# A change to a kernel

A Trainium2 kernel in Tile. Each change is traced through the code before it is run; then its result is given, and at the end why.

## The reference

~~~python
import jax, jax.numpy as jnp
from jax import lax
import numpy as np
D_MODEL = 2048
BATCH = 1
SEQ = 256
DEPTH = 1
D_A = D_MODEL
HGRN_HEAD_DIM = 128
N_HGRN_HEADS = D_A // HGRN_HEAD_DIM
D_B = D_MODEL
CONV_GROUP_DIM = 128
N_CONV_GROUPS = D_B // CONV_GROUP_DIM
CONV_WIDTH = 3
D_MIX = D_A + D_B
CHUNK = 64
PLE_DIM = 256
EPS = 1e-6
IN_SIZES = (D_A, D_A, D_A, D_A, D_A, D_B, D_B, D_B, D_B)
D_IN_TOTAL = sum(IN_SIZES)
IN_SPLITS = tuple(int(s) for s in np.cumsum(IN_SIZES)[:-1])
kernel_name = 'hymba_hgrn2_shortconv_bidir_encoder'
def _rmsnorm(x, w):
    xf = x.astype(jnp.float32)
    xf = xf * lax.rsqrt(jnp.mean(xf * xf, axis=-1, keepdims=True) + EPS)
    return (xf * w.astype(jnp.float32)).astype(x.dtype)
def _head_rmsnorm(o, w):
    b, s, _ = o.shape
    of = o.astype(jnp.float32).reshape(b, s, N_HGRN_HEADS, HGRN_HEAD_DIM)
    of = of * lax.rsqrt(jnp.mean(of * of, axis=-1, keepdims=True) + EPS)
    return (of.reshape(b, s, D_A) * w.astype(jnp.float32)).astype(o.dtype)
def _to_chunks(t):
    b, s, _ = t.shape
    return t.reshape(b, s // CHUNK, CHUNK, N_HGRN_HEADS, HGRN_HEAD_DIM).transpose(0, 3, 1, 2, 4)
def _from_chunks(t):
    b, h, n, c, d = t.shape
    return t.transpose(0, 2, 3, 1, 4).reshape(b, n * c, h * d)
def _gla_chunked(q, k, v, log_f):
    b = jnp.cumsum(log_f, axis=-2)
    b_mid = b[..., CHUNK // 2 - 1:CHUNK // 2, :]
    b_last = b[..., -1:, :]
    q_rel = q * jnp.exp(b - b_mid)
    k_rel = k * jnp.exp(b_mid - b)
    scores = jnp.einsum('bhntk,bhnsk->bhnts', q_rel, k_rel)
    mask = jnp.tril(jnp.ones((CHUNK, CHUNK), dtype=bool))
    scores = jnp.where(mask, scores, 0.0)
    o_intra = jnp.einsum('bhnts,bhnsv->bhntv', scores, v)
    q_in = q * jnp.exp(b)
    k_st = k * jnp.exp(b_last - b)
    kv = jnp.einsum('bhnsk,bhnsv->bhnkv', k_st, v)
    decay = jnp.exp(b_last[..., 0, :])
    def step(state, inp):
        d_n, kv_n = inp
        return d_n[..., None] * state + kv_n, state
    bsz, h = q.shape[0], q.shape[1]
    s0 = jnp.zeros((bsz, h, HGRN_HEAD_DIM, HGRN_HEAD_DIM), q.dtype)
    _, s_prev = lax.scan(step, s0, (jnp.moveaxis(decay, 2, 0), jnp.moveaxis(kv, 2, 0)))
    s_prev = jnp.moveaxis(s_prev, 0, 2)
    o_inter = jnp.einsum('bhntk,bhnkv->bhntv', q_in, s_prev)
    return o_intra + o_inter
def _hgrn2_direction(q, v, f_logit, lb, reverse):
    f = lb + (1.0 - lb) * jax.nn.sigmoid(f_logit)
    log_f = jnp.log(f)
    k = 1.0 - f
    if reverse:
        q, v, k, log_f = (jnp.flip(t, axis=1) for t in (q, v, k, log_f))
    o = _from_chunks(_gla_chunked(_to_chunks(q), _to_chunks(k), _to_chunks(v), _to_chunks(log_f)))
    if reverse:
        o = jnp.flip(o, axis=1)
    return o
def _hgrn2_bidirectional(q, v, f_fwd, f_bwd, lb):
    dt = q.dtype
    q32, v32 = q.astype(jnp.float32), v.astype(jnp.float32)
    o = (_hgrn2_direction(q32, v32, f_fwd.astype(jnp.float32), lb[0], False)
         + _hgrn2_direction(q32, v32, f_bwd.astype(jnp.float32), lb[1], True))
    return o.astype(dt)
def _short_conv(u, w):
    pad = CONV_WIDTH // 2
    return lax.conv_general_dilated(
        u, w[:, None, :].astype(u.dtype), window_strides=(1,), padding=((pad, pad),),
        dimension_numbers=('NWC', 'WIO', 'NWC'), feature_group_count=D_B)
def setup_inputs(seed: int = 0) -> dict:
    key = jax.random.key(seed)
    ks = jax.random.split(key, 13)
    nrm = jax.random.normal
    return {
        'x': nrm(ks[0], (BATCH, SEQ, D_MODEL), jnp.float32),
        'p': nrm(ks[1], (DEPTH, BATCH, SEQ, PLE_DIM), jnp.float32),
        'norm_w': 1.0 + 0.02 * nrm(ks[2], (DEPTH, D_MODEL), jnp.float32),
        'w_in': nrm(ks[3], (DEPTH, D_MODEL, D_IN_TOTAL), jnp.float32) * D_MODEL ** -0.5,
        'lb_theta': 0.1 * nrm(ks[4], (2, DEPTH + 1, D_A), jnp.float32),
        'hgrn_norm_w': 1.0 + 0.02 * nrm(ks[5], (DEPTH, D_A), jnp.float32),
        'conv_w': nrm(ks[6], (DEPTH, CONV_WIDTH, D_B), jnp.float32) * CONV_WIDTH ** -0.5,
        'conv_norm_w': 1.0 + 0.02 * nrm(ks[7], (DEPTH, D_B), jnp.float32),
        'w_out': nrm(ks[8], (DEPTH, D_MIX, D_MODEL), jnp.float32) * D_MIX ** -0.5,
        'w_ple': nrm(ks[9], (DEPTH, PLE_DIM, D_MODEL), jnp.float32) * PLE_DIM ** -0.5,
        'w_ple_gate': nrm(ks[10], (DEPTH, D_MODEL, D_MODEL), jnp.float32) * D_MODEL ** -0.5,
        'final_norm_w': 1.0 + 0.02 * nrm(ks[11], (D_MODEL,), jnp.float32),
    }
def reference(x, p, norm_w, w_in, lb_theta, hgrn_norm_w, conv_w, conv_norm_w,
              w_out, w_ple, w_ple_gate, final_norm_w):
    h = x
    lb_all = jnp.cumsum(jax.nn.softmax(lb_theta.astype(jnp.float32), axis=1), axis=1)
    for i in range(DEPTH):
        hn = _rmsnorm(h, norm_w[i])
        proj = hn @ w_in[i]
        q, v, f_fwd, f_bwd, z_a, b_gate, c_gate, h_b, z_b = jnp.split(proj, IN_SPLITS, axis=-1)
        o_a = _hgrn2_bidirectional(jax.nn.silu(q), v, f_fwd, f_bwd, lb_all[:, i])
        o_a = _head_rmsnorm(o_a, hgrn_norm_w[i]) * jax.nn.silu(z_a)
        y_b = b_gate * _short_conv(c_gate * h_b, conv_w[i])
        o_b = _rmsnorm(y_b, conv_norm_w[i]) * jax.nn.silu(z_b)
        h = h + jnp.concatenate([o_a, o_b], axis=-1) @ w_out[i]
        gate = jax.nn.sigmoid(h @ w_ple_gate[i])
        h = h + (p[i] @ w_ple[i]) * gate
    return _rmsnorm(h, final_norm_w)
_drawn_inputs = setup_inputs
def setup_inputs(seed=0):
    import zlib
    import numpy as np
    out = dict(_drawn_inputs(seed))
    spreads = {}
    factors = {'norm_w': 3.346,
     'lb_theta': 8.0,
     'hgrn_norm_w': 8.0,
     'conv_norm_w': 8.0,
     'final_norm_w': 2.913}
    for name, (base, spread) in spreads.items():
        noise = np.random.default_rng([zlib.crc32(name.encode()), seed]).standard_normal(out[name].shape)
        drawn = base * np.exp(spread * noise) if base else spread * noise
        out[name] = __import__('jax').numpy.asarray(drawn.astype(out[name].dtype))
    for name, factor in factors.items():
        out[name] = (out[name] * factor).astype(out[name].dtype)
    return out
~~~

## The kernel

This version passes the check below.

~~~python
from contextlib import ExitStack
import concourse.bass as bass
import concourse.tile as tile
from concourse import mybir
from concourse.masks import make_identity
from concourse._compat import with_exitstack
F32 = mybir.dt.float32
F32R = mybir.dt.float32r
U32 = mybir.dt.uint32
AF = mybir.ActivationFunctionType
ALU = mybir.AluOpType
PSUM = bass.MemoryType.PSUM
P = 128
D = 2048
T = 256
NKT = D // P
NH = 16
CH = 64
EPS = 1e-6
C_Q, C_V, C_FF, C_FB, C_ZA, C_BG, C_CG, C_HB, C_ZB = (D * i for i in range(9))
class Stream:
    def __init__(self, nc, rawp, splp, ahead):
        self.nc, self.rawp, self.splp, self.ahead = nc, rawp, splp, ahead
        self.todo = []
        self.raw = None
        self.where = []
        self.n_parts = 0
        self.parts = []
    def add(self, src, k, n, pieces=1, before=None):
        i = len(self.todo)
        self.todo.append((src, k, n, pieces, before))
        ids = [self.n_parts + h for h in range(k * n // 1024)]
        self.where += [(i, h) for h in range(len(ids))]
        self.n_parts += len(ids)
        return ids
    def ensure(self, upto):
        nc = self.nc
        while len(self.parts) <= min(upto, self.n_parts - 1):
            i = len(self.parts)
            j, h = self.where[i]
            src, k, n, pieces, before = self.todo[j]
            if h == 0:
                self.raw = self.rawp.tile([P, 2048], F32, tag="raw", name=f"raw{j}")
                dst = self.raw[:, : k * n].rearrange("p (k n) -> p k n", n=n)
                srcv = src.rearrange("(k p) n -> p k n", p=P)
                for q in range(pieces):
                    ks = slice(q * k // pieces, (q + 1) * k // pieces)
                    if before is not None:
                        before(q)
                    nc.sync.dma_start(dst[:, ks], srcv[:, ks])
            half = self.raw[:, h * 1024 : (h + 1) * 1024].rearrange("p (k n) -> p k n", n=n)
            part = self.splp.tile([P, 2048], F32R, tag="spl", name=f"spl{i}")
            v = part.rearrange("p (k s n) -> p k s n", s=2, n=n)
            nc.scalar.copy(out=v[:, :, 0, :], in_=half)
            nc.vector.tensor_tensor(out=v[:, :, 1, :], in0=half, in1=v[:, :, 0, :], op=ALU.subtract)
            self.parts.append(v)
    def get(self, i):
        self.ensure(i + self.ahead)
        return self.parts[i]
@with_exitstack
def tile_hymba_encoder(
    ctx: ExitStack,
    tc: tile.TileContext,
    x: bass.AP,
    p: bass.AP,
    norm_w: bass.AP,
    w_in: bass.AP,
    lb_theta: bass.AP,
    hgrn_norm_w: bass.AP,
    conv_w: bass.AP,
    conv_norm_w: bass.AP,
    w_out: bass.AP,
    w_ple: bass.AP,
    w_ple_gate: bass.AP,
    final_norm_w: bass.AP,
    out: bass.AP,
):
    nc = tc.nc
    act, dve, pool, pe = nc.scalar, nc.vector, nc.gpsimd, nc.tensor
    const = ctx.enter_context(tc.tile_pool(name="const", bufs=1))
    rawp = ctx.enter_context(tc.tile_pool(name="rawp", bufs=3))
    splp = ctx.enter_context(tc.tile_pool(name="splp", bufs=5))
    xsp = ctx.enter_context(tc.tile_pool(name="xsp", bufs=1))
    psg = ctx.enter_context(tc.tile_pool(name="psg", bufs=4, space=PSUM))
    psm = ctx.enter_context(tc.tile_pool(name="psm", bufs=1, space=PSUM))
    x2 = x[0].rearrange("(m p) d -> p m d", p=P)
    out2 = out[0].rearrange("(m p) d -> p m d", p=P)
    xctx = ExitStack()
    xp = xctx.enter_context(tc.tile_pool(name="xp", bufs=1, side="right"))
    xr = xp.tile([P, 2, D], F32, name="xr")
    def load_x(c):
        nc.sync.dma_start(xr[:, :, c * 512 : (c + 1) * 512], x2[:, :, c * 512 : (c + 1) * 512])
    nwr = const.tile([32, P], F32, name="nwr")
    dve.memset(nwr, 0.0)
    load_x(0)
    nc.scalar.dma_start(nwr[0:16], norm_w.rearrange("o (c p) -> (o c) p", p=P))
    ident = const.tile([P, P], F32, name="ident")
    make_identity(nc, ident)
    epst = const.tile([P, 1], F32, name="epst")
    pool.memset(epst, EPS)
    ones = const.tile([P, 1], F32, name="ones")
    pool.memset(ones, 1.0)
    vrow = const.tile([P, 2, P], F32, name="vrow")
    pool.memset(vrow, 0.0)
    nc.gpsimd.dma_start(vrow[16:32, 0, :], hgrn_norm_w.rearrange("o (c p) -> (o c) p", p=P))
    nc.gpsimd.dma_start(vrow[32:48, 0, :], conv_norm_w.rearrange("o (c p) -> (o c) p", p=P))
    nc.gpsimd.dma_start(vrow[48:96, 0, :], conv_w.rearrange("o j (c p) -> (o j c) p", p=P))
    nc.gpsimd.dma_start(vrow[0:64, 1, :], lb_theta.rearrange("d j (c p) -> (d j c) p", p=P))
    nps = psm.tile([P, 512], F32, tag="o", name="nps")
    nw = const.tile([P, 32], F32, name="nw")
    pe.transpose(nps[:, :32], nwr, ident[0:32, 0:32])
    dve.tensor_copy(nw, nps[:, :32])
    vcol = const.tile([P, 2, P], F32, name="vcol")
    hgw = vcol[:, 0, 16:32]
    cnw = vcol[:, 0, 32:48]
    cvw = vcol[:, 0, 48:96]
    th = vcol[:, 1, 0:64].rearrange("p (d j c) -> p d j c", d=2, j=2)
    mx = const.tile([P, 2, 16], F32, name="mx")
    et = const.tile([P, 2, 2, 16], F32, name="et")
    esum = const.tile([P, 2, 16], F32, name="esum")
    lb = const.tile([P, 2, 16], F32, name="lb")
    oml = const.tile([P, 2, 16], F32, name="oml")
    noml = const.tile([P, 2, 16], F32, name="noml")
    def vectors():
        vps = psm.tile([P, 512], F32, tag="o", name="vps")
        for j in range(2):
            pe.transpose(vps[:, j * P : (j + 1) * P], vrow[:, j, :], ident)
        dve.tensor_copy(vcol.rearrange("p a b -> p (a b)"), vps[:, :256])
        dve.tensor_tensor(out=mx, in0=th[:, :, 0, :], in1=th[:, :, 1, :], op=ALU.max)
        for j in range(2):
            dve.tensor_tensor(out=et[:, :, j, :], in0=th[:, :, j, :], in1=mx, op=ALU.subtract)
        act.activation(et.rearrange("p a b c -> p (a b c)"), et.rearrange("p a b c -> p (a b c)"), AF.Exp)
        dve.tensor_tensor(out=esum, in0=et[:, :, 0, :], in1=et[:, :, 1, :], op=ALU.add)
        dve.reciprocal(out=esum, in_=esum)
        dve.tensor_tensor(out=lb, in0=et[:, :, 0, :], in1=esum, op=ALU.mult)
        dve.tensor_scalar(lb, lb, 2.0**-63, None, op0=ALU.max)
        dve.tensor_tensor(out=oml, in0=et[:, :, 1, :], in1=esum, op=ALU.mult)
        dve.tensor_scalar(noml, oml, -1.0, None, op0=ALU.mult)
    smask = const.tile([P, T], F32, name="smask")
    pool.memset(smask, 1.0)
    pool.memset(smask.rearrange("p (c t) -> p c t", t=CH)[:, :, 0:1], 0.0)
    tri = const.tile([P, 4, P], F32, name="tri")
    pool.memset(tri, 1.0)
    for j in range(4):
        sgn = 1 if j < 2 else -1
        pool.affine_select(
            out=tri[:, j, :], in_=tri[:, j, :], compare_op=ALU.is_ge, fill=0.0, base=0,
            pattern=[[sgn, P]], channel_multiplier=-sgn,
        )
    scm = [const.tile([P, 4, P], F32, name=f"scm{j}") for j in range(2)]
    for t in scm:
        pool.memset(t, 0.0)
    scps = psm.tile([P, 4, P], F32, tag="sc", name="scps")
    dve.memset(scps, 0.0)
    ws = Stream(nc, rawp, splp, 3)
    def add_block256(c0):
        ids = []
        for h in range(2):
            before = None
            if not ws.todo:
                before = lambda q: load_x(1) if q else None
            elif len(ws.todo) == 1:
                before = lambda q: load_x(2 + q)
            ids += ws.add(
                w_in[0, h * 1024 : (h + 1) * 1024, c0 : c0 + 256], 8, 256, 2 if before else 1, before
            )
        return ids
    def add_block512(w, nk, c0):
        ids = []
        for h in range(nk // 4):
            ids += ws.add(w[h * 512 : (h + 1) * 512, c0 : c0 + 512], 4, 512)
        return ids
    blocks = {}
    for i in range(8):
        for c in (C_FF, C_FB, C_Q, C_ZA, C_V):
            blocks[c, i] = add_block256(c + 256 * i)
    for i in range(8):
        for c in (C_CG, C_HB, C_BG, C_ZB):
            blocks[c, i] = add_block256(c + 256 * i)
    oblocks = [add_block512(w_out[0], 32, 512 * j) for j in range(4)]
    gblocks, pblocks = [], []
    for j in range(4):
        pblocks.append(ws.add(w_ple[0, :, 512 * j : 512 * (j + 1)], 2, 512))
        gblocks.append(add_block512(w_ple_gate[0], 16, 512 * j))
    pend = []
    now = [0]
    def at(dt, fn):
        pend.append((now[0] + dt, len(pend), fn))
    def tick():
        now[0] += 1
        due = sorted(e for e in pend if e[0] <= now[0])
        for e in due:
            pend.remove(e)
        for e in due:
            e[2]()
    xs = xsp.tile([P, NKT, 2, T], F32R, tag="act", name="xs")
    def x_chunk(c):
        for kk in (2 * c, 2 * c + 1):
            tp = psm.tile([P, 2, T], F32, tag=("tr", "kv")[kk % 2], name=f"xt{kk}")
            for k in range(2):
                kt = 2 * kk + k
                for m in range(2):
                    pe.transpose(tp[:, k, m * P : (m + 1) * P], xr[:, m, kt * P : (kt + 1) * P], ident)
            for k in range(2):
                kt = 2 * kk + k
                act.activation(xs[:, kt, 0, :], tp[:, k, :], AF.Copy, scale=nw[:, kt : kt + 1])
                dve.scalar_tensor_tensor(
                    out=xs[:, kt, 1, :], in0=tp[:, k, :], scalar=nw[:, kt : kt + 1],
                    in1=xs[:, kt, 0, :], op0=ALU.mult, op1=ALU.subtract,
                )
    rx = const.tile([P, 2], F32, name="rx")
    rbc = const.tile([P, T], F32, name="rbc")
    rbc2 = const.tile([P, T], F32, name="rbc2")
    def x_norms():
        ss8 = const.tile([P, 2, 4], F32, name="ss8")
        junk = xp.tile([P, 512], F32, name="xjunk")
        junk2 = xp.tile([P, 512], F32, name="xjunk2")
        for c in range(4):
            cs = slice(c * 512, (c + 1) * 512)
            act.activation(junk, xr[:, 0, cs], AF.Square, accum_out=ss8[:, 0, c : c + 1])
            dve.scalar_tensor_tensor(
                out=junk2, in0=xr[:, 1, cs], scalar=1.0, in1=xr[:, 1, cs], op0=ALU.mult, op1=ALU.mult,
                accum_out=ss8[:, 1, c : c + 1],
            )
        dve.tensor_reduce(out=rx, in_=ss8, op=ALU.add, axis=mybir.AxisListType.X)
        act.activation(rx, rx, AF.Sqrt, bias=epst, scale=1.0 / D)
        dve.reciprocal(out=rx, in_=rx)
        rps = psm.tile([P, 512], F32, tag="o", name="rps")
        for m in range(2):
            rw = xp.tile([P, P], F32, name=f"rw{m}")
            dve.tensor_copy(rw, rx[:, m : m + 1].broadcast_to([P, P]))
            pe.matmul(rps[:, m * P : (m + 1) * P], lhsT=rw, rhs=ident, start=True, stop=True)
        dve.tensor_copy(rbc, rps[:, :T])
        dve.tensor_tensor(out=rbc2, in0=rbc, in1=rbc, op=ALU.mult)
    def gemm_in(c, i, token_major):
        acc = [psg.tile([P, 2, T], F32, tag="g", name=f"a{c}_{i}_{m}") for m in range(2)]
        ids = blocks[c, i]
        for g in range(4):
            if (c, i) == (C_FF, 0):
                x_chunk(g)
            w = ws.get(ids[g])
            for k in range(4):
                kt = 4 * g + k
                for m in range(2):
                    a = acc[m].rearrange("p a b -> p (a b)")
                    if token_major:
                        lh, ll = xs[:, kt, 0, m * P : (m + 1) * P], xs[:, kt, 1, m * P : (m + 1) * P]
                        rf, rh = w[:, k, :, :].rearrange("p s n -> p (s n)"), w[:, k, 0, :]
                    else:
                        lh, ll = w[:, k, 0, m * P : (m + 1) * P], w[:, k, 1, m * P : (m + 1) * P]
                        rf, rh = xs[:, kt, :, :].rearrange("p s n -> p (s n)"), xs[:, kt, 0, :]
                    if kt == 0:
                        pe.matmul(a, lhsT=lh, rhs=rf, start=True, stop=False)
                        pe.matmul(a[:, :T], lhsT=ll, rhs=rh, start=False, stop=False)
                    else:
                        pe.matmul(a[:, :T], lhsT=ll, rhs=rh, start=False, stop=False)
                        pe.matmul(a, lhsT=lh, rhs=rf, start=False, stop=(kt == NKT - 1))
                tick()
        return acc
    def evac(acc, dst, tmpp, token_major=False):
        for m in range(2):
            r = tmpp.tile([P, T], F32, tag="r", name="r", bufs=3)
            if token_major:
                act.activation(r, acc[m][:, 1, :], AF.Copy, scale=rx[:, m : m + 1])
                dve.scalar_tensor_tensor(
                    out=dst(m), in0=acc[m][:, 0, :], scalar=rx[:, m : m + 1], in1=r, op0=ALU.mult, op1=ALU.add
                )
            else:
                act.copy(out=r, in_=acc[m][:, 1, :])
                dve.tensor_tensor(out=dst(m), in0=acc[m][:, 0, :], in1=r, op=ALU.add)
    def by_norms(t, r, n):
        pool.tensor_tensor(out=t, in0=t, in1=r.unsqueeze(1).broadcast_to([P, n, T]), op=ALU.mult)
    def c64(t):
        return t.rearrange("p h (c t) -> p h c t", t=CH)
    def finish_pair(i, ogz, ss):
        rs = ap_.tile([P, 4], F32, tag="rs", name=f"rs{i}", bufs=2)
        act.activation(rs, ss, AF.Sqrt, bias=epst, scale=1.0 / P)
        dve.reciprocal(out=rs, in_=rs)
        for m in range(2):
            for h in range(2):
                dve.tensor_scalar(
                    ogz[:, m, h, :], ogz[:, m, h, :], rs[:, 2 * m + h : 2 * m + h + 1], None, op0=ALU.mult
                )
        def s5(h):
            hd = 2 * i + h
            tp = psm.tile([P, 512], F32, tag="tr", name=f"ogt{hd}")
            for m in range(2):
                pe.transpose(tp[:, m * P : (m + 1) * P], ogz[:, m, h, :], ident)
            act.activation(mixa[:, hd, 0, :], tp[:, :T], AF.Copy, scale=hgw[:, hd : hd + 1])
            dve.scalar_tensor_tensor(
                out=mixa[:, hd, 1, :], in0=tp[:, :T], scalar=hgw[:, hd : hd + 1],
                in1=mixa[:, hd, 0, :], op0=ALU.mult, op1=ALU.subtract,
            )
        for h in range(2):
            at(16 + 8 * h, lambda h=h: s5(h))
    last_pair = [None]
    gx = const.tile([P, 2, 2, 5], F32, name="gx")
    pool.memset(gx, 0.0)
    def mix_pair(i, xf, qt, zt, vt):
        by_norms(xf.rearrange("p a b t -> p (a b) t"), rbc, 4)
        by_norms(qt, rbc, 2)
        act.activation(xf.rearrange("p a b c -> p (a b c)"), xf.rearrange("p a b c -> p (a b c)"), AF.Sigmoid)
        for n, t in (("q", qt), ("z", zt)):
            sg = ap_.tile([P, 2, T], F32, tag="sg", name=f"s{n}{i}")
            act.activation(sg, t, AF.Sigmoid)
            pool.tensor_tensor(out=t, in0=t, in1=sg, op=ALU.mult)
        lf = ap_.tile([P, 2, 2, T], F32, tag="lf", name=f"lf{i}")
        for d in range(2):
            for h in range(2):
                hd = 2 * i + h
                act.activation(
                    lf[:, d, h, :], xf[:, d, h, :], AF.Ln,
                    bias=lb[:, d, hd : hd + 1], scale=oml[:, d, hd : hd + 1],
                )
                dve.tensor_scalar(
                    xf[:, d, h, :], xf[:, d, h, :], noml[:, d, hd : hd + 1], oml[:, d, hd : hd + 1],
                    op0=ALU.mult, op1=ALU.add,
                )
        if last_pair[0] is not None:
            last_pair[0]()
        pf = ap_.tile([P, 2, 2, T], F32, tag="pf", name=f"pf{i}")
        dd = ap_.tile([P, 2, 2, T], F32, tag="dd", name=f"dd{i}")
        pv = [pf[:, d] for d in range(2)]
        dv = [dd[:, d] for d in range(2)]
        lfl = lf.rearrange("p a b c -> p (a b c)")
        for h in range(2):
            dve.tensor_tensor_scan(
                out=pv[0][:, h, :], data0=smask, data1=lf[:, 0, h, :], initial=0.0, op0=ALU.mult, op1=ALU.add
            )
            o = (2 + h) * T - 1
            dve.tensor_tensor_scan(
                out=pv[1][:, h, :], data0=lfl[:, o : o + T], data1=smask, initial=0.0, op0=ALU.add, op1=ALU.mult
            )
        pf4, pb4, df4, db4 = c64(pv[0]), c64(pv[1]), c64(dv[0]), c64(dv[1])
        lb4 = c64(lf[:, 1])
        for h in range(2):
            dve.tensor_tensor(
                out=df4[:, h], in0=pf4[:, h], in1=pf4[:, h, :, 31:32].broadcast_to([P, 4, CH]), op=ALU.subtract
            )
            dve.tensor_tensor(
                out=db4[:, h], in0=pb4[:, h, :, 32:33].broadcast_to([P, 4, CH]), in1=pb4[:, h], op=ALU.subtract
            )
        ge = ap_.tile([P, 2, 2, 5], F32, tag="ge", name=f"ge{i}", bufs=2)
        gf, gb = gx[:, 0, :, 1:4], gx[:, 1, :, 1:4]
        dve.tensor_tensor(out=gf, in0=df4[:, :, 0:3, 63], in1=pf4[:, :, 1:4, 31], op=ALU.add)
        dve.tensor_tensor(out=gb, in0=pb4[:, :, 1:4, 32], in1=lb4[:, :, 0:3, 63], op=ALU.add)
        dve.tensor_tensor(out=gb, in0=gb, in1=db4[:, :, 0:3, 63], op=ALU.subtract)
        act.activation(ge.rearrange("p a b c -> p (a b c)"), gx.rearrange("p a b c -> p (a b c)"), AF.Exp)
        for d in range(2):
            act.activation(pv[d], dv[d], AF.Exp)
            act.activation(dv[d], dv[d], AF.Exp, scale=-1.0)
            dve.tensor_tensor(out=dv[d], in0=xf[:, d], in1=dv[d], op=ALU.mult)
            dve.tensor_tensor(out=pv[d], in0=qt, in1=pv[d], op=ALU.mult)
        qr, kr = pf, dd
        kc = ap_.tile([P, 2, 2, P], F32, tag="kc", name=f"kc{i}")
        qc = ap_.tile([P, 2, 2, P], F32, tag="qc", name=f"qc{i}")
        for dst, src, d, half in ((kc, kr, 0, 0), (qc, qr, 0, 1), (kc, kr, 1, 1), (qc, qr, 1, 0)):
            g = ge[:, d, :, 1 - half : 5 - half : 3]
            pool.tensor_tensor(
                out=c64(dst[:, d]), in0=c64(src[:, d, :, half * P : (half + 1) * P]),
                in1=g.unsqueeze(3).broadcast_to([P, 2, 2, CH]), op=ALU.mult,
            )
        ogz = ap_.tile([P, 2, 2, P], F32, tag="ogz", name=f"ogz{i}", bufs=2)
        ss = ap_.tile([P, 4], F32, tag="ss", name=f"ss{i}", bufs=2)
        st = {}
        def s1(h):
            tp = psm.tile([P, 512], F32, tag="tr", name=f"kt{i}_{h}")
            for d in range(2):
                pe.transpose(tp[:, d * P : (d + 1) * P], kc[:, d, h, :], ident)
            ktile = ap_.tile([P, 2, P], F32, tag="kt", name=f"kts{i}_{h}")
            act.copy(out=ktile.rearrange("p a b -> p (a b)"), in_=tp[:, : 2 * P])
            st["kt", h] = ktile
        def s2(h):
            for hf in range(2):
                for d in range(2):
                    c0, c1 = 2 * hf, 2 * hf + 1
                    first, second = (c0, c1) if d == 0 else (c1, c0)
                    sc = scps[:, 2 * d + hf, :]
                    def mm(lhsT, s0, n, rhs, t0, w):
                        pe.matmul(sc[s0 : s0 + n, t0 : t0 + w], lhsT=lhsT, rhs=rhs, start=True, stop=True)
                    def diag(c, kt, ko, more):
                        e, l = (0, 32) if d == 0 else (32, 0)
                        o = CH * (c - c0)
                        q = qr[:, d, h, CH * c : CH * c + CH]
                        if more:
                            q = qc[:, d, h, :]
                            ql = q[:, 32:128] if d == 0 else q[:, 0:96]
                            mm(kt[:, ko + e : ko + e + 32], o + e, 32, q, 0, 128)
                            mm(kt[:, ko + l : ko + l + 32], o + l, 32, ql, 32 if d == 0 else 0, 96)
                        else:
                            mm(kt[:, ko + e : ko + e + 32], o + e, 32, q, o, 64)
                            mm(kt[:, ko + l : ko + l + 32], o + l, 32, q[:, l : l + 32], o + l, 32)
                    leaves = hf == d
                    if leaves:
                        of = CH * (first - c0)
                        mm(kc[:, d, h, of : of + CH], of, 64, qr[:, d, h, CH * second : CH * second + CH],
                           CH * (second - c0), 64)
                    diag(first, kr[:, d, h, :], CH * first, not leaves)
                    diag(second, kr[:, d, h, :], CH * second, False)
            sm = scm[h]
            dve.copy_predicated(sm, tri.bitcast(U32), scps)
            s = ap_.tile([P, 2, P], F32, tag="s", name=f"s{i}_{h}", bufs=2)
            pool.tensor_tensor(out=s, in0=sm[:, 0:2, :], in1=sm[:, 2:4, :], op=ALU.add)
            st["s", h] = s
        def s3(h):
            kv = psm.tile([P, 512], F32, tag="kv", name=f"kv{i}_{h}")
            for d in range(2):
                pe.matmul(
                    kv[:, d * P : (d + 1) * P], lhsT=st["kt", h][:, d, :], rhs=vt[:, d, h * P : (h + 1) * P],
                    start=True, stop=True,
                )
            sv = ap_.tile([P, 2, P], F32, tag="sv", name=f"sv{i}_{h}")
            dve.tensor_tensor(
                out=sv, in0=kv[:, : 2 * P].rearrange("p (d v) -> p d v", d=2),
                in1=ge[:, :, h, 2:3].broadcast_to([P, 2, P]), op=ALU.mult,
            )
            st["sv", h] = sv
        def s4(h):
            o = psm.tile([P, 512], F32, tag="o", name=f"o{i}_{h}")
            for m in range(2):
                om = o[:, m * P : (m + 1) * P]
                pe.matmul(om, lhsT=st["s", h][:, m, :], rhs=vt[:, m, h * P : (h + 1) * P], start=True, stop=False)
                pe.matmul(om, lhsT=qc[:, 1 - m, h, :], rhs=st["sv", h][:, 1 - m, :], start=False, stop=True)
            junk = ap_.tile([P, P], F32, tag="jk", name=f"jk{i}_{h}")
            for m in range(2):
                act.activation(
                    junk, o[:, m * P : (m + 1) * P], AF.Square, accum_out=ss[:, 2 * m + h : 2 * m + h + 1]
                )
            dve.tensor_tensor(
                out=ogz[:, :, h, :], in0=o[:, : 2 * P].rearrange("p (m v) -> p m v", m=2),
                in1=zt[:, :, h * P : (h + 1) * P], op=ALU.mult,
            )
        base = 20
        for h in range(2):
            at(base + 14 * h, lambda h=h: s1(h))
            at(base + 14 * h + 2, lambda h=h: s2(h))
            at(base + 14 * h + 6, lambda h=h: s3(h))
            at(base + 14 * h + 12, lambda h=h: s4(h))
        last_pair[0] = lambda: finish_pair(i, ogz, ss)
    acc0 = gemm_in(C_FF, 0, False)
    x_norms()
    vectors()
    xctx.close()
    mctx = ExitStack()
    mixp = mctx.enter_context(tc.tile_pool(name="mixp", bufs=1, side="right", reuse_waits="tile"))
    mixa = mixp.tile([P, NH, 2, T], F32R, name="mixa")
    actx = ExitStack()
    ap_ = actx.enter_context(tc.tile_pool(name="ap", bufs=1, side="right", reuse_waits="tile"))
    for i in range(8):
        xf = ap_.tile([P, 2, 2, T], F32, tag="xf", name=f"xf{i}", bufs=2)
        evac(acc0 if i == 0 else gemm_in(C_FF, i, False), lambda m: xf[:, 0, m, :], ap_)
        evac(gemm_in(C_FB, i, False), lambda m: xf[:, 1, m, :], ap_)
        qt = ap_.tile([P, 2, T], F32, tag="qt", name=f"qt{i}")
        evac(gemm_in(C_Q, i, False), lambda m: qt[:, m, :], ap_)
        zt = ap_.tile([P, 2, T], F32, tag="zt", name=f"zt{i}")
        evac(gemm_in(C_ZA, i, True), lambda m: zt[:, m, :], ap_, True)
        vt = ap_.tile([P, 2, T], F32, tag="vt", name=f"vt{i}")
        mix_pair(i, xf, qt, zt, vt)
        evac(gemm_in(C_V, i, True), lambda m: vt[:, m, :], ap_, True)
    mixb = None
    if True:
        bctx = ExitStack()
        ctmp = bctx.enter_context(tc.tile_pool(name="ctmp", bufs=1, side="left"))
        ub = [ctmp.tile([P, 2, T + 2], F32, name=f"ub{j}") for j in range(2)]
        for t in ub:
            pool.memset(t, 0.0)
        ysum = ctmp.tile([P, 2, T], F32, name="ysum")
        pool.memset(ysum, 0.0)
        for i in range(8):
            cg = ctmp.tile([P, 2, T], F32, tag="cg", name=f"cg{i}", bufs=2)
            evac(gemm_in(C_CG, i, False), lambda m: cg[:, m, :], ctmp)
            hb = ctmp.tile([P, 2, T], F32, tag="hb", name=f"hb{i}", bufs=2)
            evac(gemm_in(C_HB, i, False), lambda m: hb[:, m, :], ctmp)
            if i == 0:
                last_pair[0]()
            u = ub[i % 2]
            by_norms(cg, rbc2, 2)
            pool.tensor_tensor(out=u[:, :, 1 : T + 1], in0=cg, in1=hb, op=ALU.mult)
            for m in range(2):
                ct = 2 * i + m
                dve.tensor_scalar(cg[:, m, :], u[:, m, 0:T], cvw[:, ct : ct + 1], None, op0=ALU.mult)
                for j in (1, 2):
                    dve.scalar_tensor_tensor(
                        out=cg[:, m, :], in0=u[:, m, j : j + T], scalar=cvw[:, 16 * j + ct : 16 * j + ct + 1],
                        in1=cg[:, m, :], op0=ALU.mult, op1=ALU.add,
                    )
            evac(gemm_in(C_BG, i, False), lambda m: hb[:, m, :], ctmp)
            pool.tensor_tensor(out=cg, in0=cg, in1=hb, op=ALU.mult)
            y2 = ctmp.tile([P, 2, T], F32, tag="y2", name=f"y2_{i}")
            act.activation(y2, cg, AF.Square)
            pool.tensor_tensor(out=ysum, in0=ysum, in1=y2, op=ALU.add)
            evac(gemm_in(C_ZB, i, False), lambda m: hb[:, m, :], ctmp)
            by_norms(hb, rbc, 2)
            sz = ctmp.tile([P, 2, T], F32, tag="szb", name=f"szb{i}")
            act.activation(sz, hb, AF.Sigmoid)
            for m in range(2):
                ct = 2 * i + m
                dve.scalar_tensor_tensor(
                    out=hb[:, m, :], in0=hb[:, m, :], scalar=cnw[:, ct : ct + 1], in1=sz[:, m, :],
                    op0=ALU.mult, op1=ALU.mult,
                )
            pool.tensor_tensor(out=cg, in0=cg, in1=hb, op=ALU.mult)
            if i == 0:
                assert not pend
                actx.close()
                bp = mctx.enter_context(tc.tile_pool(name="bp", bufs=1, side="right", reuse_waits="tile"))
                mixb = bp.tile([P, NH, 2, T], F32R, name="mixb")
            act.copy(out=mixb[:, 2 * i : 2 * i + 2, 0, :], in_=cg)
            dve.tensor_tensor(
                out=mixb[:, 2 * i : 2 * i + 2, 1, :], in0=cg, in1=mixb[:, 2 * i : 2 * i + 2, 0, :], op=ALU.subtract
            )
        rb = const.tile([P, 2], F32, name="rb")
        def norm_b():
            rp = psm.tile([P, 512], F32, tag="kv", name="rp")
            for m in range(2):
                for h in range(2):
                    pe.matmul(
                        rp[:, m : m + 1], lhsT=ysum[:, h, m * P : (m + 1) * P], rhs=ones,
                        start=(h == 0), stop=(h == 1),
                    )
            dve.tensor_tensor(out=rb, in0=rp[:, 0:2], in1=rx, op=ALU.mult)
            dve.tensor_tensor(out=rb, in0=rb, in1=rx, op=ALU.mult)
            act.activation(rb, rb, AF.Sqrt, bias=epst, scale=1.0 / D)
            dve.reciprocal(out=rb, in_=rb)
            dve.tensor_tensor(out=rb, in0=rb, in1=rx, op=ALU.mult)
        at(4, norm_b)
    for _ in range(6):
        tick()
    assert not pend, pend
    bctx.close()
    hp = ctx.enter_context(tc.tile_pool(name="hp", bufs=1, side="left", reuse_waits="tile"))
    hh = hp.tile([P, 2, D], F32, name="hh")
    nc.scalar.dma_start(hh, x2)
    ht = xsp.tile([P, NKT, 2, T], F32R, tag="act", name="ht")
    def gemm_tok(acc, ids, lhs, start, stop):
        kt = 0
        n = len(ids) * 2
        for g in ids:
            w = ws.get(g)
            for k in range(2):
                for m in range(2):
                    lh, ll = lhs(kt, 0)[:, m * P : (m + 1) * P], lhs(kt, 1)[:, m * P : (m + 1) * P]
                    pe.matmul(acc[m], lhsT=lh, rhs=w[:, k, 0, :], start=(start and kt == 0), stop=False)
                    pe.matmul(acc[m], lhsT=lh, rhs=w[:, k, 1, :], start=False, stop=False)
                    pe.matmul(acc[m], lhsT=ll, rhs=w[:, k, 0, :], start=False, stop=(stop and kt == n - 1))
                tick()
                kt += 1
    pr = hp.tile([P, 2, T], F32, name="pr")
    nc.scalar.dma_start(pr, p[0, 0].rearrange("(m p) d -> p m d", p=P))
    pt = hp.tile([P, 2, 2, T], F32R, name="pt")
    tp = psm.tile([P, 512], F32, tag="tr", name="ptp")
    for k in range(2):
        for m in range(2):
            pe.transpose(tp[:, k * T + m * P : k * T + (m + 1) * P], pr[:, m, k * P : (k + 1) * P], ident)
    tpv = tp.rearrange("p (k t) -> p k t", k=2)
    act.copy(out=pt[:, :, 0, :], in_=tpv)
    dve.tensor_tensor(out=pt[:, :, 1, :], in0=tpv, in1=pt[:, :, 0, :], op=ALU.subtract)
    def h_transposed(j, kk):
        tp = psm.tile([P, 512], F32, tag="tr" if kk == 0 else "kv", name=f"ht{j}_{kk}")
        for k in range(2):
            kt = 4 * j + 2 * kk + k
            for m in range(2):
                pe.transpose(tp[:, k * T + m * P : k * T + (m + 1) * P], hh[:, m, kt * P : (kt + 1) * P], ident)
        kt = 4 * j + 2 * kk
        tpv = tp.rearrange("p (k t) -> p k t", k=2)
        act.copy(out=ht[:, kt : kt + 2, 0, :], in_=tpv)
        dve.tensor_tensor(out=ht[:, kt : kt + 2, 1, :], in0=tpv, in1=ht[:, kt : kt + 2, 0, :], op=ALU.subtract)
    for j in range(4):
        cs = slice(512 * j, 512 * (j + 1))
        pa = [psg.tile([P, 512], F32, tag="g", name=f"pa{j}_{m}") for m in range(2)]
        gemm_tok(pa, oblocks[j][:8], lambda kt, s: mixa[:, kt, s, :], True, True)
        for m in range(2):
            dve.tensor_tensor(out=hh[:, m, cs], in0=pa[m], in1=hh[:, m, cs], op=ALU.add)
        pb = [psg.tile([P, 512], F32, tag="g", name=f"pb{j}_{m}") for m in range(2)]
        gemm_tok(pb, oblocks[j][8:], lambda kt, s: mixb[:, kt, s, :], True, True)
        for m in range(2):
            dve.scalar_tensor_tensor(
                out=hh[:, m, cs], in0=pb[m], scalar=rb[:, m : m + 1], in1=hh[:, m, cs], op0=ALU.mult, op1=ALU.add
            )
        for kk in range(2):
            at(2 + kk, lambda j=j, kk=kk: h_transposed(j, kk))
    mctx.close()
    gp = ctx.enter_context(tc.tile_pool(name="gp", bufs=1, side="right", reuse_waits="tile"))
    fw = gp.tile([P, D], F32, name="fw")
    nc.scalar.dma_start(fw, final_norm_w.rearrange("(o d) -> o d", o=1).broadcast_to([P, D]))
    ssf = const.tile([P, 2, 4], F32, name="ssf")
    for j in range(4):
        cs = slice(512 * j, 512 * (j + 1))
        pp = [psm.tile([P, 512], F32, tag=("o", "sc")[m], name=f"pp{j}_{m}") for m in range(2)]
        gemm_tok(pp, pblocks[j], lambda kt, s: pt[:, kt, s, :], True, True)
        pl = []
        for m in range(2):
            t = gp.tile([P, 512], F32, tag="pl", name=f"pl{j}_{m}", bufs=4)
            act.copy(out=t, in_=pp[m])
            pl.append(t)
        pg = [psg.tile([P, 512], F32, tag="g", name=f"pg{j}_{m}") for m in range(2)]
        gemm_tok(pg, gblocks[j], lambda kt, s: ht[:, kt, s, :], True, True)
        for m in range(2):
            gt = gp.tile([P, 512], F32, tag="gt", name=f"gt{j}_{m}", bufs=2)
            act.activation(gt, pg[m], AF.Sigmoid)
            dve.tensor_tensor(out=gt, in0=gt, in1=pl[m], op=ALU.mult)
            dve.tensor_tensor(out=hh[:, m, cs], in0=gt, in1=hh[:, m, cs], op=ALU.add)
            act.activation(gt, hh[:, m, cs], AF.Square, accum_out=ssf[:, m, j : j + 1])
            pool.tensor_tensor(out=hh[:, m, cs], in0=hh[:, m, cs], in1=fw[:, cs], op=ALU.mult)
    rf = const.tile([P, 2], F32, name="rf")
    dve.tensor_reduce(out=rf, in_=ssf, op=ALU.add, axis=mybir.AxisListType.X)
    act.activation(rf, rf, AF.Sqrt, bias=epst, scale=1.0 / D)
    dve.reciprocal(out=rf, in_=rf)
    for q in range(2):
        cs = slice(1024 * q, 1024 * (q + 1))
        dve.tensor_scalar(hh[:, 0, cs], hh[:, 0, cs], rf[:, 0:1], None, op0=ALU.mult)
        act.mul(hh[:, 1, cs], hh[:, 1, cs], rf[:, 1:2])
        nc.sync.dma_start(out2[:, 0, cs], hh[:, 0, cs])
        nc.scalar.dma_start(out2[:, 1, cs], hh[:, 1, cs])
_INS = ['x', 'p', 'norm_w', 'w_in', 'lb_theta', 'hgrn_norm_w', 'conv_w', 'conv_norm_w',
        'w_out', 'w_ple', 'w_ple_gate', 'final_norm_w']
_OUTS = [((1, 256, 2048), 'float32')]
def kernel(**inputs):
    import numpy as _np
    import concourse.bacc as _bacc
    import concourse.tile as _tile
    from concourse import mybir as _mybir
    from concourse.bass_utils import run_bass_kernel_spmd as _run
    nc = _bacc.Bacc("TRN2", target_bir_lowering=False, num_devices=1)
    arrays, args = {}, []
    for name in _INS:
        a = _np.ascontiguousarray(inputs[name])
        arrays[f"in_{name}_dram"] = a
        args.append(nc.dram_tensor(f"in_{name}_dram", a.shape, _mybir.dt.from_np(a.dtype), kind="ExternalInput").ap())
    for i, (shape, dtype) in enumerate(_OUTS):
        dt = _mybir.dt.from_np(_np.dtype(dtype))
        args.append(nc.dram_tensor(f"out_{i}_dram", shape, dt, kind="ExternalOutput").ap())
    with _tile.TileContext(nc) as tc:
        tile_hymba_encoder(tc, *args)
    r = _run(nc, [arrays], core_ids=[0])
    return r.results[0]["out_0_dram"]
~~~

## The check

Each version is built for the chip and then run in the instruction-level simulator with its race detector on. The run must end, and the outputs must be finite and agree with the reference within bounds. A version can fail by a data race, a semaphore race, a deadlock, NaN or inf, wrong values, a read of memory that it has not written, or a refusal by the build. The simulator fills memory that was never written with NaN and refuses most reads of bytes that still belong to an earlier tile. Tile gives a tile its slot at its first write; tiles of one tag take their slots in the order in which the code first writes them, while other ready work may be reordered; a deadlock over slots is found when the kernel is built.

## Change 1, to the kernel above

~~~diff
--- before.py
+++ after.py
@@ -51,8 +51,12 @@
             half = self.raw[:, h * 1024 : (h + 1) * 1024].rearrange("p (k n) -> p k n", n=n)
             part = self.splp.tile([P, 2048], F32R, tag="spl", name=f"spl{i}")
             v = part.rearrange("p (k s n) -> p k s n", s=2, n=n)
-            nc.scalar.copy(out=v[:, :, 0, :], in_=half)
-            nc.vector.tensor_tensor(out=v[:, :, 1, :], in0=half, in1=v[:, :, 0, :], op=ALU.subtract)
+            kp = 1024 // n
+            step = max(1, min(kp, k // pieces))
+            for q in range(0, kp, step):
+                r, hi, lo = half[:, q : q + step], v[:, q : q + step, 0, :], v[:, q : q + step, 1, :]
+                nc.scalar.copy(out=hi, in_=r)
+                nc.vector.tensor_tensor(out=lo, in0=r, in1=hi, op=ALU.subtract)
             self.parts.append(v)
     def get(self, i):
         self.ensure(i + self.ahead)
@@ -88,12 +92,17 @@
     xctx = ExitStack()
     xp = xctx.enter_context(tc.tile_pool(name="xp", bufs=1, side="right"))
     xr = xp.tile([P, 2, D], F32, name="xr")
-    def load_x(c):
-        nc.sync.dma_start(xr[:, :, c * 512 : (c + 1) * 512], x2[:, :, c * 512 : (c + 1) * 512])
+    def load_x(c0, c1):
+        nc.sync.dma_start(xr[:, :, c0:c1], x2[:, :, c0:c1])
+    load_x(0, 256)
     nwr = const.tile([32, P], F32, name="nwr")
-    dve.memset(nwr, 0.0)
-    load_x(0)
-    nc.scalar.dma_start(nwr[0:16], norm_w.rearrange("o (c p) -> (o c) p", p=P))
+    pool.memset(nwr, 0.0)
+    nc.gpsimd.dma_start(nwr[0:16], norm_w.rearrange("o (c p) -> (o c) p", p=P))
+    wz = const.tile([P, P], F32, name="wz")
+    dve.memset(wz, 0.0)
+    wps = psg.tile([P, 512], F32, tag="g", name="wps")
+    for _ in range(8):
+        pe.matmul(wps[:, :P], lhsT=wz, rhs=wz, start=True, stop=True)
     ident = const.tile([P, P], F32, name="ident")
     make_identity(nc, ident)
     epst = const.tile([P, 1], F32, name="epst")
@@ -156,14 +165,12 @@
     def add_block256(c0):
         ids = []
         for h in range(2):
-            before = None
+            pieces, before = 1, None
             if not ws.todo:
-                before = lambda q: load_x(1) if q else None
+                pieces, before = 4, lambda q: q in (1, 2) and load_x(*((256, 512), (512, 1024))[q - 1])
             elif len(ws.todo) == 1:
-                before = lambda q: load_x(2 + q)
-            ids += ws.add(
-                w_in[0, h * 1024 : (h + 1) * 1024, c0 : c0 + 256], 8, 256, 2 if before else 1, before
-            )
+                pieces, before = 2, lambda q: load_x(1024 + 512 * q, 1536 + 512 * q)
+            ids += ws.add(w_in[0, h * 1024 : (h + 1) * 1024, c0 : c0 + 256], 8, 256, pieces, before)
         return ids
     def add_block512(w, nk, c0):
         ids = []
@@ -179,9 +186,14 @@
             blocks[c, i] = add_block256(c + 256 * i)
     oblocks = [add_block512(w_out[0], 32, 512 * j) for j in range(4)]
     gblocks, pblocks = [], []
-    for j in range(4):
-        pblocks.append(ws.add(w_ple[0, :, 512 * j : 512 * (j + 1)], 2, 512))
-        gblocks.append(add_block512(w_ple_gate[0], 16, 512 * j))
+    gcols = ((0, 512), (512, 512), (1024, 512), (1536, 256), (1792, 256))
+    for c0, n in gcols:
+        if c0 % 512 == 0:
+            pblocks.append(ws.add(w_ple[0, :, c0 : c0 + 512], 2, 512))
+        if n == 512:
+            gblocks.append(add_block512(w_ple_gate[0], 16, c0))
+        else:
+            gblocks.append(sum((ws.add(w_ple_gate[0, h * 1024 : (h + 1) * 1024, c0 : c0 + n], 8, n) for h in range(2)), []))
     pend = []
     now = [0]
     def at(dt, fn):
@@ -532,19 +544,18 @@
     hh = hp.tile([P, 2, D], F32, name="hh")
     nc.scalar.dma_start(hh, x2)
     ht = xsp.tile([P, NKT, 2, T], F32R, tag="act", name="ht")
-    def gemm_tok(acc, ids, lhs, start, stop):
-        kt = 0
-        n = len(ids) * 2
-        for g in ids:
-            w = ws.get(g)
-            for k in range(2):
-                for m in range(2):
-                    lh, ll = lhs(kt, 0)[:, m * P : (m + 1) * P], lhs(kt, 1)[:, m * P : (m + 1) * P]
-                    pe.matmul(acc[m], lhsT=lh, rhs=w[:, k, 0, :], start=(start and kt == 0), stop=False)
-                    pe.matmul(acc[m], lhsT=lh, rhs=w[:, k, 1, :], start=False, stop=False)
-                    pe.matmul(acc[m], lhsT=ll, rhs=w[:, k, 0, :], start=False, stop=(stop and kt == n - 1))
-                tick()
-                kt += 1
+    def gemm_tok(acc, ids, lhs, n, ms=(0, 1)):
+        kp = 1024 // n
+        nk = len(ids) * kp
+        for kt in range(nk):
+            w = ws.get(ids[kt // kp])
+            k = kt % kp
+            for m in ms:
+                lh, ll = lhs(kt, 0)[:, m * P : (m + 1) * P], lhs(kt, 1)[:, m * P : (m + 1) * P]
+                pe.matmul(acc[m], lhsT=lh, rhs=w[:, k, 0, :], start=(kt == 0), stop=False)
+                pe.matmul(acc[m], lhsT=lh, rhs=w[:, k, 1, :], start=False, stop=False)
+                pe.matmul(acc[m], lhsT=ll, rhs=w[:, k, 0, :], start=False, stop=(kt == nk - 1))
+            tick()
     pr = hp.tile([P, 2, T], F32, name="pr")
     nc.scalar.dma_start(pr, p[0, 0].rearrange("(m p) d -> p m d", p=P))
     pt = hp.tile([P, 2, 2, T], F32R, name="pt")
@@ -568,11 +579,11 @@
     for j in range(4):
         cs = slice(512 * j, 512 * (j + 1))
         pa = [psg.tile([P, 512], F32, tag="g", name=f"pa{j}_{m}") for m in range(2)]
-        gemm_tok(pa, oblocks[j][:8], lambda kt, s: mixa[:, kt, s, :], True, True)
+        gemm_tok(pa, oblocks[j][:8], lambda kt, s: mixa[:, kt, s, :], 512)
         for m in range(2):
             dve.tensor_tensor(out=hh[:, m, cs], in0=pa[m], in1=hh[:, m, cs], op=ALU.add)
         pb = [psg.tile([P, 512], F32, tag="g", name=f"pb{j}_{m}") for m in range(2)]
-        gemm_tok(pb, oblocks[j][8:], lambda kt, s: mixb[:, kt, s, :], True, True)
+        gemm_tok(pb, oblocks[j][8:], lambda kt, s: mixb[:, kt, s, :], 512)
         for m in range(2):
             dve.scalar_tensor_tensor(
                 out=hh[:, m, cs], in0=pb[m], scalar=rb[:, m : m + 1], in1=hh[:, m, cs], op0=ALU.mult, op1=ALU.add
@@ -583,35 +594,51 @@
     gp = ctx.enter_context(tc.tile_pool(name="gp", bufs=1, side="right", reuse_waits="tile"))
     fw = gp.tile([P, D], F32, name="fw")
     nc.scalar.dma_start(fw, final_norm_w.rearrange("(o d) -> o d", o=1).broadcast_to([P, D]))
-    ssf = const.tile([P, 2, 4], F32, name="ssf")
-    for j in range(4):
-        cs = slice(512 * j, 512 * (j + 1))
-        pp = [psm.tile([P, 512], F32, tag=("o", "sc")[m], name=f"pp{j}_{m}") for m in range(2)]
-        gemm_tok(pp, pblocks[j], lambda kt, s: pt[:, kt, s, :], True, True)
-        pl = []
-        for m in range(2):
-            t = gp.tile([P, 512], F32, tag="pl", name=f"pl{j}_{m}", bufs=4)
-            act.copy(out=t, in_=pp[m])
-            pl.append(t)
-        pg = [psg.tile([P, 512], F32, tag="g", name=f"pg{j}_{m}") for m in range(2)]
-        gemm_tok(pg, gblocks[j], lambda kt, s: ht[:, kt, s, :], True, True)
-        for m in range(2):
-            gt = gp.tile([P, 512], F32, tag="gt", name=f"gt{j}_{m}", bufs=2)
-            act.activation(gt, pg[m], AF.Sigmoid)
-            dve.tensor_tensor(out=gt, in0=gt, in1=pl[m], op=ALU.mult)
-            dve.tensor_tensor(out=hh[:, m, cs], in0=gt, in1=hh[:, m, cs], op=ALU.add)
-            act.activation(gt, hh[:, m, cs], AF.Square, accum_out=ssf[:, m, j : j + 1])
-            pool.tensor_tensor(out=hh[:, m, cs], in0=hh[:, m, cs], in1=fw[:, cs], op=ALU.mult)
+    ssf = const.tile([P, 2, 5], F32, name="ssf")
     rf = const.tile([P, 2], F32, name="rf")
-    dve.tensor_reduce(out=rf, in_=ssf, op=ALU.add, axis=mybir.AxisListType.X)
-    act.activation(rf, rf, AF.Sqrt, bias=epst, scale=1.0 / D)
-    dve.reciprocal(out=rf, in_=rf)
-    for q in range(2):
-        cs = slice(1024 * q, 1024 * (q + 1))
-        dve.tensor_scalar(hh[:, 0, cs], hh[:, 0, cs], rf[:, 0:1], None, op0=ALU.mult)
-        act.mul(hh[:, 1, cs], hh[:, 1, cs], rf[:, 1:2])
-        nc.sync.dma_start(out2[:, 0, cs], hh[:, 0, cs])
-        nc.scalar.dma_start(out2[:, 1, cs], hh[:, 1, cs])
+    dummy = const.tile([P, 1], F32, name="dummy")
+    def gated(j, m, cs, pg, pl):
+        n = cs.stop - cs.start
+        gt = gp.tile([P, 512], F32, tag="gt", name=f"gt{j}_{m}", bufs=2)
+        act.activation(gt[:, :n], pg, AF.Sigmoid)
+        last = gt
+        dve.tensor_tensor(out=gt[:, :n], in0=gt[:, :n], in1=pl, op=ALU.mult)
+        dve.tensor_tensor(out=hh[:, m, cs], in0=gt[:, :n], in1=hh[:, m, cs], op=ALU.add)
+        act.activation(gt[:, :n], hh[:, m, cs], AF.Square, accum_out=ssf[:, m, j : j + 1])
+        pool.tensor_tensor(out=hh[:, m, cs], in0=hh[:, m, cs], in1=fw[:, cs], op=ALU.mult)
+    def finish(m):
+        r = rf[:, m : m + 1]
+        dve.tensor_reduce(out=r, in_=ssf[:, m, :], op=ALU.add, axis=mybir.AxisListType.X)
+        act.activation(r, r, AF.Sqrt, bias=epst, scale=1.0 / D)
+        dve.reciprocal(out=r, in_=r)
+        for q, (c0, c1) in enumerate(((0, 640), (640, 1152), (1152, 1792), (1792, 2048))):
+            cs = slice(c0, c1)
+            if q % 2 == 0:
+                dve.tensor_scalar(hh[:, m, cs], hh[:, m, cs], r, None, op0=ALU.mult)
+            else:
+                act.mul(hh[:, m, cs], hh[:, m, cs], r)
+            (nc.sync if q % 2 == 0 else nc.scalar).dma_start(out2[:, m, cs], hh[:, m, cs])
+    for j, (c0, n) in enumerate(gcols):
+        cs = slice(c0, c0 + n)
+        if c0 % 512 == 0:
+            pp = [psm.tile([P, 512], F32, tag=("o", "sc")[m], name=f"pp{j}_{m}") for m in range(2)]
+            gemm_tok(pp, pblocks[c0 // 512], lambda kt, s: pt[:, kt, s, :], 512)
+            pl = []
+            for m in range(2):
+                t = gp.tile([P, 512], F32, tag="pl", name=f"pl{j}_{m}", bufs=4)
+                act.copy(out=t, in_=pp[m])
+                pl.append(t)
+        pg = [psg.tile([P, 512], F32, tag="g", name=f"pg{j}_{m}")[:, :n] for m in range(2)]
+        po = slice(c0 % 512, c0 % 512 + n)
+        if j < len(gcols) - 1:
+            gemm_tok(pg, gblocks[j], lambda kt, s: ht[:, kt, s, :], n)
+            for m in range(2):
+                gated(j, m, cs, pg[m], pl[m][:, po])
+        else:
+            for m in range(2):
+                gemm_tok(pg, gblocks[j], lambda kt, s: ht[:, kt, s, :], n, (m,))
+                gated(j, m, cs, pg[m], pl[m][:, po])
+                finish(m)
 _INS = ['x', 'p', 'norm_w', 'w_in', 'lb_theta', 'hgrn_norm_w', 'conv_w', 'conv_norm_w',
         'w_out', 'w_ple', 'w_ple_gate', 'final_norm_w']
 _OUTS = [((1, 256, 2048), 'float32')]
~~~

### Trace

1. Diff in order.
 - `Stream.ensure`: the hi/lo split becomes a loop of `step` k-rows over `half` and `v`; tags "raw" and "spl" keep 3 and 5 slots.
 - `load_x(c0, c1)` takes column bounds; the one direct call becomes `load_x(0, 256)`. `nwr` memset and load move to gpsimd.
 - New `wz` [128,128] F32 and `wps` (psg tag "g"), eight matmuls.
 - `add_block256`: `pieces`/`before` become 4 with x ranges (256,512), (512,1024), then 2 with (1024,1536), (1536,2048).
 - `gcols`: five gate blocks, the last two 256 wide.
 - `gemm_tok` takes width `n` and `ms`; its callers change.
 - Tail: `ssf` [P,2,5], `dummy`, `gated`, `finish(m)`, a split last block, four output slices per m.

2. Split loop. For the first weight tile k=8, n=256, pieces=4: `kp = 1024 // n` = 4 and `step` = max(1, min(4, 2)) = 2, so q = 0, 2. Second tile: pieces=2, step 4, one trip. Later k=8 tiles: min(4, 8) = 4. For k=4, n=512: kp=2, step=2. For w_ple, k=2, n=512: step 2. In every case step divides kp, so all of `v[:, :, 0, :]` and `v[:, :, 1, :]` is written, and each `lo` reads the `hi` of the same rows just before it. The split is complete.

3. Weight DMA pieces. With pieces=4, `ks = slice(q * k // pieces, (q + 1) * k // pieces)` gives 0:2, 2:4, 4:6, 6:8, all eight rows. The callback `q in (1, 2) and load_x(*((256, 512), (512, 1024))[q - 1])` does nothing for q=0 and 3, loads 256:512 at q=1 and 512:1024 at q=2. The second tile loads 1024:1536 and 1536:2048. Together with 0:256 every column of `xr` is loaded once. Coverage is right; the remaining question is when, in code order, each piece is loaded relative to its reader.

4. Readers of `xr`. The first is `x_chunk`, called in `gemm_in` for (C_FF, 0), whose lines the diff leaves alone:
 `if (c, i) == (C_FF, 0): x_chunk(g)`
 `w = ws.get(ids[g])`
 At g=0 the call to `x_chunk(0)` precedes the first `ws.get`. Inside it `for kk in (2 * c, 2 * c + 1)` gives kk=0, 1, and `kt = 2 * kk + k` gives kt=0, 1, 2, 3. The transposes read `xr[:, m, kt * P : (kt + 1) * P]`: columns 0:128, 128:256, 256:384, 384:512.

5. What has been written by then? Is there an earlier `ensure` that would have run the callbacks? `ws.add` only appends to `todo`, `where` and `n_parts`; the callback is stored, not called. `before(q)` runs only within `ensure`, and `ensure` is called only from `get`. `get` is called in `gemm_in` and `gemm_tok`; the first GEMM is `acc0 = gemm_in(C_FF, 0, False)`. `add_block256` is likewise construction only. So before `x_chunk(0)` the sole write to `xr` is `load_x(0, 256)`, which fills columns 0:256 for both m.

6. Consequently kt=0 and 1 read loaded data, while kt=2 and 3 (`xt1`, tag "kv") read columns 256:512 with no earlier write. In the version before, `load_x(0)` wrote 0:512, which exactly covered `x_chunk(0)`; the callbacks needed to serve only g=1 onward. For g=1, `get(ids[0])` has run `ensure(3)`, which creates parts 0..3 and so issues both raw tiles and every later x range; columns 512:2048 are therefore in time.

7. Can the scheduler repair the order? Tile derives dependencies from the order in which the code traces accesses. The read of 256:512 comes first, so the later DMA of 256:512 is a write after that read and is made to wait for it. There is no read-after-write edge from the DMA to the transposes. The order of the fault is therefore fixed, not a matter of timing. `xr` is the first tile on the right side, so no earlier tile's values lie there either; the bytes are never-written ones, which the simulator fills with NaN. A transpose through the identity would carry these into `tp`, then `xs[:, 2]` and `xs[:, 3]`, and all projections.

8. `nwr` and warm-up. `pool.memset(nwr, 0.0)` comes before the gpsimd DMA to rows 0:16, and Tile orders the overlap. `wz` is zeroed by `dve.memset` before the matmuls; `wps[:, :P]` is 128 fp32 columns in one bank, with start=True. The psg pool has four banks and psm has tags "o", "sc", "tr", "kv", making eight banks of the 8 the Trainium skill gives. `wps` is not used later, so its slot can be reused by the accumulators.

9. Gate blocks. At c0=1536 `pblocks` gains one entry, at 1792 none since 1792 % 512 = 256; thus four entries, read as `pblocks[c0 // 512]`. The 256-wide blocks contribute two adds of 8*256 = 2048 elements, 2 parts each, four parts per block. `gemm_tok` has kp=4, nk=16: kt=0 uses ids[0] row 0, kt=7 ids[1] row 3, kt=15 ids[3] row 3. For n=512, kp=2 and eight ids again give 16.

10. Last block with `ms` of one element: m=1 re-reads all four parts after m=0. Would their slots have been reused? They are the final four parts in the stream; `ensure` clamps to `n_parts - 1`, and "spl" has five slots, so nothing displaces them. `pg[0]` and `pg[1]` are separate tiles, so the second group's start flag cannot clear the first group's bits in another bank. `pl` survives j=3 to j=4 since `pl` is rebuilt only when c0 % 512 == 0, with four buffers.

11. Tail. `gated` writes `ssf[:, m, j]` for j=0..4, and `finish(m)` reads five columns of its own m after j=4. The four slices 0:640, 640:1152, 1152:1792, 1792:2048 cover 2048. `dummy` is never accessed and `last` is unused. Tail accesses are all preceded by their writers.

12. Weighing. Everything after the front is consistent; the one fault is the narrowed first x load against the unchanged `x_chunk(0)`. It is met on every schedule at the second group of transposes. Its nature is a read of `xr` columns 256:512 before any write, with NaN as the consequence. The forecast is a failure reported as a read of unwritten memory, with NaN on the way as the nearest alternative label.

Verdict before the run: it reads memory that it has not written, or goes out of bounds (chance of passing: 4 in 100).

### Result

The version produced NaN or inf.

~~~text
NonfiniteError: xt1_150 has 32768 nan elements, 100%
~~~

## Trying a fix

Step 6 found this fault: `xt1` is the tile that takes the unwritten columns 256:512. The 32768 NaN elements, 100%, are 128 × 256, one `tp[:, k, :]` read. Getting the weights before `x_chunk(g)` traces every x load first and keeps the change's interleaved queue.

~~~diff
--- before.py
+++ after.py
@@ -249,7 +249,7 @@
         ids = blocks[c, i]
         for g in range(4):
+            w = ws.get(ids[g])
             if (c, i) == (C_FF, 0):
                 x_chunk(g)
-            w = ws.get(ids[g])
             for k in range(4):
                 kt = 4 * g + k
~~~

At g=0, `get(ids[0])` now runs `ensure(3)`, so all callbacks load `xr` before `x_chunk(0)` reads it. Parts 0 to 3 fit five "spl" slots and two raw tiles fit three; part 5 reuses a slot whose matmuls are already traced. No deadlock follows from that. The tail, hidden so far by the NaN, recounts cleanly in gates and slices, so a pass is likely. Chance of passing: 92 in 100.

The patched version passed the check.

The pass confirms the cause and the cure: all loads of `xr` are now traced before `x_chunk(0)`, with the printed DMA order kept; the patched version was not run on a chip. It gives up only code order: the splits of parts 0 to 3 now stand ahead of the first copies into `xs`. The unused `dummy` and `last` could go. The other hunks passed together, and none was tested alone.

## Why change 1 failed

A Tile dependency follows traced order, and the simulator fills unwritten memory with NaN: a load traced after its reader is made to wait for that reader. Before the change, the direct `load_x(0)` covered all that `x_chunk(0)` reads, so callbacks run by the later `ws.get` were early enough. A chip would be harmed too: the transposes would take whatever bytes lay in `xr`, so the projections would be wrong (not run).

The trace in hindsight. The cause is right; the reported form was not the one ranked first. Steps 4 to 6 decided it, and step 7 gave the ordering and the NaN.

Step 12 is false in "a failure reported as a read of unwritten memory": the message is a NonfiniteError on `xt1`, which step 12 kept only as the nearest alternative.

The first result settles the front only; the patched version leaves the split loop, gate blocks and tail unchanged, so its pass covers them in the simulator. The trace named no second fault, and the runs showed none.

To carry over. When a load is narrowed, split or moved, find where each part of it is traced (for a callback, the call that runs it) and check that this comes before the first reader of those columns, because a Tile dependency follows traced order.
